# A change to a kernel

A Trainium2 kernel in Tile. Each change is traced through the code before it is run; then its result is given, and at the end why.

## The inputs

From the reference program:

~~~python
D_MODEL = 2048
BATCH = 1
SEQ = 256
DEPTH = 1
N_FOX_HEADS = 8
FOX_HEAD_DIM = D_MODEL // 16
FOX_WIDTH = N_FOX_HEADS * FOX_HEAD_DIM
N_MLSTM_HEADS = 4
MLSTM_V_DIM = D_MODEL // 8
MLSTM_QK_DIM = MLSTM_V_DIM // 2
MLSTM_WIDTH = N_MLSTM_HEADS * MLSTM_V_DIM
MLSTM_QK_WIDTH = N_MLSTM_HEADS * MLSTM_QK_DIM
MIX_WIDTH = FOX_WIDTH + MLSTM_WIDTH
CONV_WIDTH = 4
D_FF = ((8 * D_MODEL // 3 + 255) // 256) * 256
Q_BLOCK = 128
MLSTM_CHUNK = 64
N_ADA = 9
ALPHA = (2 * DEPTH) ** 0.25
BETA = (8 * DEPTH) ** -0.25
LN_EPS = 1e-5
COL_FOX_Q = 0
COL_FOX_K = COL_FOX_Q + FOX_WIDTH
COL_FOX_V = COL_FOX_K + FOX_WIDTH
COL_FOX_F = COL_FOX_V + FOX_WIDTH
COL_MLSTM_Q = COL_FOX_F + N_FOX_HEADS
COL_MLSTM_K = COL_MLSTM_Q + MLSTM_QK_WIDTH
COL_MLSTM_V = COL_MLSTM_K + MLSTM_QK_WIDTH
COL_MLSTM_I = COL_MLSTM_V + MLSTM_WIDTH
COL_MLSTM_F = COL_MLSTM_I + N_MLSTM_HEADS
COL_MLSTM_O = COL_MLSTM_F + N_MLSTM_HEADS
IN_WIDTH = COL_MLSTM_O + MLSTM_WIDTH
_drawn_inputs = setup_inputs
def setup_inputs(seed: int = 0) -> dict:
    key = jax.random.key(seed)
    ks = jax.random.split(key, 24)
    f32 = jnp.float32
    def nrm(k, shape, s):
        return jax.random.normal(k, shape, f32) * s
    D = D_MODEL
    return {
        'x': nrm(ks[0], (BATCH, SEQ, D), 1.0),
        'c': nrm(ks[1], (BATCH, D), 1.0),
        'w_ada': nrm(ks[2], (DEPTH, D, N_ADA * D), 0.1 * D ** -0.5),
        'b_ada': nrm(ks[3], (DEPTH, N_ADA * D), 0.01),
        'ffn1_w_in': nrm(ks[4], (DEPTH, D, 2 * D_FF), D ** -0.5),
        'ffn1_w_out': nrm(ks[5], (DEPTH, D_FF, D), BETA * D_FF ** -0.5),
        'ln1_g': 1.0 + nrm(ks[6], (DEPTH, D), 0.05),
        'ln1_b': nrm(ks[7], (DEPTH, D), 0.02),
        'w_in': nrm(ks[8], (DEPTH, D, IN_WIDTH), D ** -0.5),
        'fox_f_bias': jnp.linspace(1.0, 6.0, N_FOX_HEADS, dtype=f32)[None, :] + nrm(ks[9], (DEPTH, N_FOX_HEADS), 0.1),
        'mlstm_conv_w': nrm(ks[10], (DEPTH, CONV_WIDTH, 2 * MLSTM_QK_WIDTH), CONV_WIDTH ** -0.5),
        'mlstm_conv_b': nrm(ks[11], (DEPTH, 2 * MLSTM_QK_WIDTH), 0.02),
        'mlstm_i_bias': nrm(ks[12], (DEPTH, N_MLSTM_HEADS), 0.1),
        'mlstm_f_bias': jnp.linspace(3.0, 6.0, N_MLSTM_HEADS, dtype=f32)[None, :] + nrm(ks[13], (DEPTH, N_MLSTM_HEADS), 0.1),
        'mlstm_norm_g': 1.0 + nrm(ks[14], (DEPTH, MLSTM_WIDTH), 0.05),
        'w_out': nrm(ks[15], (DEPTH, MIX_WIDTH, D), BETA * MIX_WIDTH ** -0.5),
        'ln2_g': 1.0 + nrm(ks[16], (DEPTH, D), 0.05),
        'ln2_b': nrm(ks[17], (DEPTH, D), 0.02),
        'ffn2_w_in': nrm(ks[18], (DEPTH, D, 2 * D_FF), D ** -0.5),
        'ffn2_w_out': nrm(ks[19], (DEPTH, D_FF, D), BETA * D_FF ** -0.5),
        'ln3_g': 1.0 + nrm(ks[20], (DEPTH, D), 0.05),
        'ln3_b': nrm(ks[21], (DEPTH, D), 0.02),
    }
def setup_inputs(seed=0):
    import zlib
    import numpy as np
    out = dict(_drawn_inputs(seed))
    spreads = {}
    factors = {'b_ada': 5.098,
     'mlstm_conv_b': 7.331,
     'mlstm_i_bias': 200.0,
     'mlstm_norm_g': 6.076,
     'ln2_b': 2.802,
     'ln3_b': 2.772}
    for name, (base, spread) in spreads.items():
        noise = np.random.default_rng([zlib.crc32(name.encode()), seed]).standard_normal(out[name].shape)
        drawn = base * np.exp(spread * noise) if base else spread * noise
        out[name] = __import__('jax').numpy.asarray(drawn.astype(out[name].dtype))
    for name, factor in factors.items():
        out[name] = (out[name] * factor).astype(out[name].dtype)
    return out
~~~

## The kernel

This version passes the check below. Parts that the changes do not touch are left out, as marked.

~~~python
from contextlib import ExitStack, contextmanager
import concourse.bass as bass
import concourse.tile as tile
from concourse import mybir
from concourse._compat import with_exitstack
F32 = mybir.dt.float32
F32R = mybir.dt.float32r
AF = mybir.ActivationFunctionType
ALU = mybir.AluOpType
AX = mybir.AxisListType
PSUM = bass.MemoryType.PSUM
P = 128
T = 256
D = 2048
KD = D // P
DFF = 5632
KF = DFF // P
ALPHA = 2.0 ** 0.25
EPS = 1e-5
NFH = 8
NMH = 4
MV = 256
C_FQ, C_FK, C_FV = 0, 1024, 2048
C_MQ, C_MK, C_MV, C_MO = 3080, 3592, 4104, 5136
QK_SCALE = 128.0 ** -0.5
NEG = -1.0e30
# ... lines 27 to 34 left out
):
    nc = tc.nc
    V, S, G_, PE, SP = nc.vector, nc.scalar, nc.gpsimd, nc.tensor, nc.sync
    cst = ctx.enter_context(tc.tile_pool(name="cst", bufs=1))
    wp = ctx.enter_context(tc.tile_pool(name="wp", bufs=1))
    def gap(pool, nbytes, name):
        pool.tile([P, nbytes // 4], F32, tag=name, name=name)
    wp.tile([P, 4, 520], F32, tag="raw", bufs=3, name="raw_place")
    gap(wp, 320, "gap_hi")
    wp.tile([P, 1024], F32R, tag="hi", bufs=6, name="hi_place")
    wp.tile([P, 10], F32, tag="sums", bufs=4, name="sums_place")
    wp.tile([P, 2, 3], F32, tag="nm", bufs=4, name="nm_place")
    wp.tile([P, 1024], F32R, tag="lo", bufs=6, name="lo_place")
    ap = ctx.enter_context(tc.tile_pool(name="ap", bufs=1))
    sm = ctx.enter_context(tc.tile_pool(name="sm", bufs=2))
    pm = ctx.enter_context(tc.tile_pool(name="pm", bufs=5, space=PSUM))
    pa = ctx.enter_context(tc.tile_pool(name="pa", bufs=3, space=PSUM))
    def mm_tile(name):
        return pm.tile([P, 512], F32, tag="mm", name=name)
    def aux_tile(name):
        return pa.tile([P, 512], F32, tag="aux", name=name)
    ident = cst.tile([P, P], F32, name="ident")
# ... lines 57 to 59 left out
    tri = ap.tile([P, 2 * P], F32, tag="ahi", name="tri")
# ... lines 61 to 63 left out
    trir = cst.tile([P, 2 * P], F32R, name="trir")
# ... lines 65 to 67 left out
    crow = ap.tile([KD, P], F32, tag="alo", name="crow")
    SP.dma_start(crow, c[0].rearrange("(k p) -> k p", p=P))
    res = cst.tile([P, 2, D], F32, name="res")
    for a in range(2):
        SP.dma_start(res[:, a, :], x[0, a * P:(a + 1) * P, :])
    csil = cst.tile([P, KD], F32, name="csil")
# ... lines 74 to 76 left out
    bcol = cst.tile([P, 9, KD], F32, name="bcol")
    mhalf = cst.tile([P, 8], F32, name="mhalf")
    G_.memset(mhalf, -0.5)
    def load_bcol():
        brow = ap.tile([72, 2, P], F32, tag="ahi", name="brow")
        SP.dma_start(brow, b_ada[0].rearrange("(h r p) -> r h p", h=2, p=P))
        bps = aux_tile("bps")
        for i in range(2):
            PE.transpose(bps[:, i * 72:(i + 1) * 72], brow[:, i, :], ident[:72, :72])
        V.tensor_copy(bcol.rearrange("p v k -> p (v k)"), bps[:, :144])
        for v in (1, 4, 7):
            V.tensor_scalar_add(bcol[:, v, :], bcol[:, v, :], 1.0)
    gbias = cst.tile([P, 16], F32, name="gbias")
    hcol = cst.tile([P, 8, 6], F32, name="hcol")
    def load_mixer_smalls():
        hrow = ap.tile([6, 1024], F32, tag="acc", name="hrow")
# ... lines 93 to 106 left out
    def pinned():
        with ExitStack() as s:
            for i in pin.values():
                s.enter_context(tc.issue_after(i))
            yield
    def split(src, hi, lo):
        S.copy(hi, src)
        return V.tensor_tensor(out=lo, in0=src, in1=hi.bitcast(F32), op=ALU.subtract)
    scsh = cst.tile([P, 9, KD], F32, name="scsh")
    gate = cst.tile([P, D], F32, name="gate")
    def pair_cols(v, j):
        return w_ada[0, :, v * D:(v + 2) * D].rearrange("k (v n) -> k v n", v=2)[:, :, j * 512:(j + 1) * 512]
    def ada_acc(acc, raw, k):
        if k == 0:
            V.tensor_scalar_mul(acc, raw, csil[:, k:k + 1])
        else:
            V.scalar_tensor_tensor(out=acc, in0=raw, scalar=csil[:, k:k + 1], in1=acc,
                                   op0=ALU.mult, op1=ALU.add)
    def ada_split(acc, tag):
        ahi = ap.tile([P, 512], F32R, tag="ahi", name=f"ahi{tag}")
        alo = ap.tile([P, 512], F32R, tag="alo", name=f"alo{tag}")
        split(acc, ahi, alo)
        return ahi, alo
    def ada_sum(parts, tag):
        bc = aux_tile(f"bc{tag}")
        for i in range(2):
            PE.matmul(bc, onesr, parts[i], start=i == 0, stop=i == 1)
        return bc
    def ada_pair(v, js):
        for j in js:
            src = pair_cols(v, j)
            acc = ap.tile([P, 2, 512], F32, tag="acc", name=f"acc{v}_{j}")
            for k in range(KD):
                raw = ap.tile([P, 2, 512], F32, tag="araw", bufs=2, name=f"ar{v}_{j}_{k}")
# ... lines 141 to 143 left out
            for i in range(2):
# ... lines 145 to 148 left out
                dg = ap.tile([P, 4, P], F32, tag="alo", name=f"dg{v}_{j}_{i}")
# ... lines 150 to 154 left out
    def ada_gate(v, s):
        for j in range(2):
            c0 = v * D + j * 1024
            acc = ap.tile([P, 1024], F32, tag="acc", name=f"acc{v}_{j}")
            for k in range(KD):
                raw = ap.tile([P, 1024], F32, tag="araw", bufs=2, name=f"ar{v}_{j}_{k}")
# ... lines 161 to 175 left out
    PAUSE = 1
    def ada_queue(*parts):
        def gen():
            for p in parts:
                yield from p
                parts_done[0] += 1
                yield PAUSE
        ada_left["g"] = gen()
    parts_done = [0]
    owed = [0]
    def pump(n):
        owed[0] += n
        while owed[0] >= 1:
            with pinned():
                got = next(ada_left["g"], 0)
            if got is PAUSE:
                break
            owed[0] -= 1
    def need(n):
        while parts_done[0] < n and next(ada_left["g"], 0) != 0:
            owed[0] = 0
    def rsqrt(dst, vv):
        n = vv.shape[-1]
        gap(sm, n * 4, f"rq{n}")
        G_.tensor_tensor(out=dst, in0=vv, in1=mhalf[:, :n], op=ALU.pow)
    def together(*gens):
        gens = list(gens)
        while gens:
            gens = [g for g in gens if next(g, 0) is None]
    def row_std(mv, rs, st):
        V.bn_aggr(mv, st)
        yield
        V.tensor_scalar_add(mv[:, 1:2], mv[:, 1:2], EPS)
        yield
        rsqrt(rs, mv[:, 1:2])
        yield
    def small(n, tag, name):
        return (wp if tag == "sums" else sm).tile([P, n], F32, tag=tag, bufs=4, name=name)
    def stat_tile(tag):
        return sm.tile([P, 4, 6], F32, tag="st", bufs=6, name=f"st_{tag}")
    seq = [0]
    def ntag():
        seq[0] += 1
        return str(seq[0])
    def modulate_both(v, j, rs, xT):
        xf = npool.tile([P, 4, T], F32, tag="xf", name=f"xf{ntag()}")
# ... lines 222 to 242 left out
    def modulate_tile(v, a, k0, nk, rs, xT, xs=None, on_v=False):
        ts_ = slice(a * P, (a + 1) * P)
        n = npool.tile([P, nk * P], F32, tag="n", bufs=2, name=f"n_{ntag()}")
# ... lines 246 to 255 left out
        xf = npool.tile([P, nk, P], F32, tag="xf" if xs is None else "xe", bufs=2 if xs is None else 6,
# ... lines 257 to 271 left out
        yield V.tensor_tensor(out=lo, in0=xf, in1=hi.bitcast(F32), op=ALU.subtract)
    def new_xT(tag):
        return (xp.tile([P, KD, T], F32R, name=f"xhi_{tag}"), xp.tile([P, KD, T], F32R, name=f"xlo_{tag}"))
    def load_w(src, nk, w, name, by_parts=False, behind=None, into=None):
        raw = wp.tile([P, nk, w], F32, tag="raw", bufs=3, name=f"raw_{name}")
# ... lines 277 to 280 left out
        for q in range(nk // h):
# ... lines 282 to 293 left out
            hi = wp.tile([P, h, w], F32R, tag="hi", bufs=6, name=f"hi_{name}{q}")
            lo = wp.tile([P, h, w], F32R, tag="lo", bufs=6, name=f"lo_{name}{q}")
# ... lines 296 to 301 left out
    def mm3(o, ah, al, bh, bl, start, stop):
        PE.matmul(o, ah, bh, start=start, stop=False)
        PE.matmul(o, ah, bl, start=False, stop=False)
        PE.matmul(o, al, bh, start=False, stop=stop)
    def cols_form_a(src, c0, outs, xT, name, npump, halves=(0, 1)):
        xhi, xlo = xT
        for kh in halves:
            for k8, hi, lo in load_w(src[kh * 1024:(kh + 1) * 1024, c0:c0 + 256], 8, 256, f"{name}_{kh}"):
                k = kh * 8 + k8
                for f in range(2):
                    fs = slice(f * P, (f + 1) * P)
                    mm3(outs[f], hi[:, fs], lo[:, fs], xhi[:, k, :], xlo[:, k, :],
                        k == 8 * halves[0], k == 8 * halves[-1] + 7)
            npump()
    def ffn_in(w, xT, hT, j0, tag, npump):
        for j in range(j0, DFF // 256):
            ps = [mm_tile(f"gu_{tag}{j}_{f}") for f in range(2)]
            for gu in range(2):
                last = gu and j == DFF // 256 - 1
                cols_form_a(w, gu * DFF + j * 256, [p[:, gu * T:(gu + 1) * T] for p in ps], xT,
                            f"{tag}i{j}_{gu}", (lambda: None) if last else npump)
            for f in range(2):
                sg = sm.tile([P, T], F32, tag="sg", bufs=2, name=f"sg_{tag}{j}_{f}")
                S.activation(sg, ps[f][:, :T], AF.Silu)
                pin["h"] = V.tensor_tensor(out=hT[:, 2 * j + f, :], in0=sg, in1=ps[f][:, T:], op=ALU.mult).ins
        for _ in range(2):
            npump()
    def out_proj(w, rows, nk, tag, npump, finish, before=None, turned=False, spare=None):
        st = [stat_tile(f"{tag}{a}") for a in range(2)]
        nheld = 4 if spare else 3
        col = 0
        late = []
        def catch_up(n):
            while n and late:
                if next(late[0], 0) == 0:
                    late.pop(0)
                else:
                    n -= 1
        for width in (1024, 512, 512):
            nb, kn = width // 512, 2048 // width
            nu = nk // kn
            us = list(range(nu))
            if turned:
                us = us[nu // 2:] + us[nu // 4:nu // 2] + us[:nu // 4]
            ps = {(a, b): mm_tile(f"o_{tag}{col}{a}{b}") for b in range(nb) for a in range(2)}
            lastg = col + width == D
            held = []
            def products(a, args):
                ts_ = slice(a * P, (a + 1) * P)
                for k, hh, hl, hi, lo in args:
                    for b in range(nb):
                        mm3(ps[a, b], hh[:, ts_], hl[:, ts_], hi[:, b * 512:(b + 1) * 512],
                            lo[:, b * 512:(b + 1) * 512], k == us[0] * kn, k == us[-1] * kn + kn - 1)
            def add_up(a, ps=ps, col=col, bs=range(nb)):
                for b in bs:
                    cs = slice(col + b * 512, col + (b + 1) * 512)
                    r = res[:, a, cs]
                    V.tensor_tensor(out=ps[a, b], in0=ps[a, b], in1=gate[:, cs], op=ALU.mult)
                    yield
                    V.scalar_tensor_tensor(out=r, in0=r, scalar=ALPHA, in1=ps[a, b],
                                           op0=ALU.mult, op1=ALU.add)
                    yield
                    V.bn_stats(st[a][:, col // 512 + b, :], r)
                    yield
# ... lines 366 to 389 left out
            if lastg:
                catch_up(99)
                finish(lambda a: products(a, held), add_up, st)
            else:
                col += width
    def ln_params(g, b, tag):
        lg = lnp.tile([P, D], F32, tag="lg", name=f"lg_{tag}")
        lb = lnp.tile([P, D], F32, tag="lb", name=f"lb_{tag}")
        SP.dma_start(lg, g.to_broadcast([P, D]))
        SP.dma_start(lb, b.to_broadcast([P, D]))
        return lg, lb
# ... lines 401 to 440 left out
    def boundary(add_up, st, lgb, v, tag, xT, entry, nk, raws):
# ... lines 442 to 446 left out
        def w_hi():
            k = len(ws)
            hi = wp.tile([P, 1024], F32R, tag="hi", bufs=6, name=f"hi_{tag}e{k}")
            S.copy(hi, raws[k // 2][:, k % 2, :])
            ws.append((k, hi, wp.tile([P, 1024], F32R, tag="lo", bufs=6, name=f"lo_{tag}e{k}")))
        def w_lo(k):
            V.tensor_tensor(out=ws[k][2], in0=raws[k // 2][:, k % 2, :], in1=ws[k][1].bitcast(F32), op=ALU.subtract)
# ... lines 454 to 526 left out
            def first(a, j):
                r = res[:, a, j * 1024:(j + 1) * 1024]
                V.scalar_tensor_tensor(out=r, in0=r, scalar=mv[a][:, 0:1], in1=lgb[0][:, j * 1024:(j + 1) * 1024],
                                       op0=ALU.subtract, op1=ALU.mult)
            def second(a, c0, c1):
                r = res[:, a, c0:c1]
                V.scalar_tensor_tensor(out=r, in0=r, scalar=rs[a], in1=lgb[1][:, c0:c1], op0=ALU.mult, op1=ALU.add)
                SP.dma_start(out[0, a * P:(a + 1) * P, c0:c1], r)
# ... lines 535 to 547 left out
        def split_products(a, k, hi, lo, start, stop):
            ts_ = slice(a * P, (a + 1) * P)
            for b in range(2):
                bs = slice(b * 512, (b + 1) * 512)
                mm3(ps[a, b], xT[0][:, k, ts_], xT[1][:, k, ts_], hi[:, bs], lo[:, bs], start, stop)
# ... lines 553 to 566 left out
    def entry_of(load, got, u0, u1):
        for u in range(u0, u1):
            got[u] = []
            for item in load(u):
                got[u].append(item)
                yield
    R_F, R_IN, R_OUT, R_MX, R_A, R_B = 1.25, 1.2, 1, 1.42, 1.05, .6
    NP = 2
    right = dict(side="right")
    def at(rate):
        return lambda: pump(rate)
    NE = 24
    class Rows:
        def __init__(self, early, late):
            self.parts = early, late
        def __getitem__(self, key):
            p, f, t = key
            a, b = (f.start, f.stop) if isinstance(f, slice) else (f, f + 1)
            assert b <= NE or a >= NE
            r = self.parts[a >= NE][p, a % NE if a < NE else a - NE:b if b <= NE else b - NE, t]
            return r if isinstance(f, slice) else r[:, 0, :]
    hp = tc.alloc_tile_pool(name="hp1", bufs=1)
    h_late = hp.tile([P, KF - NE, T], F32, name="hT1b")
    h0 = [hp.tile([P, 2, T], F32R, name=f"h0_{i}") for i in range(2)]
    hp_early = tc.alloc_tile_pool(name="hp1e", bufs=1)
    hT = Rows(hp_early.tile([P, NE, T], F32, name="hT1a"), h_late)
    ep = tc.alloc_tile_pool(name="ep1", bufs=1)
    xp = tc.alloc_tile_pool(name="xp1", bufs=1, **right)
    npool = tc.alloc_tile_pool(name="np1", bufs=1, **right)
    xT = new_xT("f1")
    W1 = ffn1_w_in[0]
    def first_columns(j, acc, mb, ws, shifts=None):
        cps = aux_tile(f"cp{j}"), mm_tile(f"cq{j}")
        def column(q):
            cp = cps[q % 2][:, q:q + 2]
            qs = slice(q * P, (q + 1) * P)
            for v in range(2):
                if shifts is None:
                    PE.matmul(cp[:, v:v + 1], acc[:, v, qs], ones[:, 0:1], start=True, stop=True)
                elif v:
                    PE.matmul(cp[:, 1:2], acc[:, qs], ones[:, 0:1], start=True, stop=True)
                else:
                    PE.matmul(cp[:, 0:1], shifts[:, qs], ones[0:1, 0:1], start=True, stop=True)
            k = 4 * j + q
            V.tensor_tensor(out=scsh[:, 0:2, k:k + 1], in0=cp.unsqueeze(2), in1=bcol[:, 0:2, k:k + 1], op=ALU.add)
# ... lines 612 to 623 left out
    def first_ada0(ws):
# ... lines 625 to 627 left out
        shifts = ap.tile([P, 2, 512], F32, tag="acc", name="shifts")[0:1, 0, :]
        spots = [hT[:, 4 * i:4 * i + 4, :].rearrange("p f t -> p (f t)") for i in range(KF // 4)] + [gate[:, 1024:]]
        spots = [r.rearrange("p (v n) -> p v n", v=2) for r in spots]
        for k in range(KD):
            if k in (12, 13):
                raw = ap.tile([P, 2, 512], F32, tag="araw", bufs=2, name=f"ar0_0_{k}")
            elif k == 14:
                next(ws)
                raw = ep.tile([P, 2, 512], F32, tag="aw", name=f"ar0_0_{k}")
# ... lines 637 to 654 left out
    def first_ada(j):
        src = pair_cols(0, j)
        if j % 2:
            acc = ap.tile([P, 2, 512], F32, tag="acc", name=f"acc0_{j}")
        else:
            acc = gate[:, :1024].rearrange("p (v n) -> p v n", v=2)
        for k in range(KD):
            where, tag, n = (ep, "aw", 1) if k % 3 == 2 else (ap, "araw", 2)
            raw = where.tile([P, 2, 512], F32, tag=tag, bufs=n, name=f"ar0_{j}_{k}")
# ... lines 664 to 677 left out
    NS = 12
    def first_part(f0, f1):
        if f0 < KF:
            return hT[:, f0:f1, :]
        return gate[:, 1024 + (f0 - KF) * T:1024 + (f1 - KF) * T].rearrange("p (f t) -> p f t", t=T)
    def first_w(j, i):
        c0 = (i % 2) * DFF + i // 2 * 512
        for k, hi, lo in load_w(W1[j * 512:(j + 1) * 512, c0:c0 + 512], 4, 512, f"s{j}_{i}",
                                not i + j):
            yield 4 * j + k, hi, lo
    def first_in(j, i, ws):
# ... lines 689 to 697 left out
        for b, ps in enumerate(pss):
# ... lines 699 to 704 left out
            if j == 3 and gu:
                for f in range(f0, f0 + 2):
                    sg = sm.tile([P, T], F32, tag="sg", bufs=2, name=f"sgs{f}")
# ... lines 708 to 710 left out
    def ws_halves():
        it = first_w(0, 0)
        for _ in range(2):
            ws.extend(next(it) for _ in range(2))
            yield
# ... lines 716 to 739 left out
                    s.enter_context(tc.issue_after(x_cast[0]))
                    s.enter_context(tc.issue_after(pin["x"]))
                first_in(j, i, ws if i + j == 0 else first_w(j, i))
            for _ in range((2, 1, 2, 1, 2, 2, 1, 2, 1, 2, 1, 0)[i] if j < 3 else i not in (4, 9, 11)):
                with pinned():
                    next(fa, 0)
            if j == 3 and i > 2:
                pump(R_F)
    npool.release()
    ep.release()
    ffn_in(W1, xT, hT, NS, "f1", at(R_IN))
    xp.release()
    lnp = tc.alloc_tile_pool(name="ln1", bufs=1, **right)
    lgb = ln_params(ln1_g, ln1_b, "1")
    for t in ("hhi", "hlo"):
        lnp.tile([P, 2, T], F32R, tag=t, bufs=6, name=f"{t}_place")
    gap(lnp, 320, "gap_h")
    need(1)
    W = w_in[0]
    def mo_raw(u):
        raw = wp.tile([P, 2, 1024], F32, tag="raw", bufs=3, name=f"raw_mo{u}")
        SP.dma_start(raw, W[u * 256:(u + 1) * 256, C_MO:C_MO + 1024].rearrange("(k p) n -> p k n", p=P))
        return raw
    def mo_load(u):
        for k, hi, lo in load_w(W[u * 256:(u + 1) * 256, C_MO:C_MO + 1024], 2, 1024, f"mo_{u}", u == 3):
            yield 2 * u + k, hi, lo
    ent = {}
    def finish1(products, add_up, st):
        need(2)
        products(0)
        products(1)
        ent["dead"].release()
        hp.release()
        ent["xp"] = tc.alloc_tile_pool(name="xp2", bufs=1)
        gap(ent["xp"], 544, "gap_x")
        ent["np"] = tc.alloc_tile_pool(name="np2", bufs=1)
        ent["f"] = (add_up, st)
    def h_rows(k):
        if first:
            hhi, hlo = first.pop()
        else:
            hhi = lnp.tile([P, 2, T], F32R, tag="hhi", bufs=6, name=f"hh{ntag()}")
            hlo = lnp.tile([P, 2, T], F32R, tag="hlo", bufs=6, name=f"hl{ntag()}")
        split(hT[:, k:k + 2, :], hhi, hlo)
        return [(hhi[:, q, :], hlo[:, q, :]) for q in range(2)]
    first = [h0]
    def dead_rows():
        hp_early.release()
        ent["dead"] = dp = tc.alloc_tile_pool(name="dead", bufs=1)
        his, los = ([dp.tile([P, 2, 512], F32R, name=f"d{x}{q}") for q in range(2)] for x in ("hi", "lo"))
        for i in range(2):
            first.append([dp.tile([P, 2, T], F32R, name=f"d{x}{i}") for x in ("hh", "hl")])
        return [(his[q], [los[q]]) for q in range(2)]
    out_proj(ffn1_w_out[0], h_rows, KF, "f1", at(R_OUT), finish1, spare=dead_rows)
    xp, npool = ent["xp"], ent["np"]
    xT = new_xT("mx")
    raws = [mo_raw(u) for u in range(3)]
    mow = {}
    fence, _, xs, ws = boundary(*ent["f"], lgb, 3, "1", xT, entry_of(mo_load, mow, 3, 6), KD, raws)
    lnp.release()
    def sigmoid_table():
        q = sm.tile([P, 1], F32, tag="rq1", name="rq_table")
        tc.keep_in_program_order(S.activation(q, mhalf[:, :1], AF.Sigmoid))
    mps = {(a, b): mm_tile(f"mo{a}{b}") for a in range(2) for b in range(2)}
    with tc.issue_after(fence.ins):
        cols_1024(raws, xs, ws, mow, mo_load, mps, xT, at(R_MX), 0, 8, sigmoid_table)
    npool.release()
    xhi, xlo = xT
    mx = tc.alloc_tile_pool(name="mx", bufs=1, **right)
    yF = mx.tile([P, NFH, T], F32, tag="yF", name="yF")
    def m_tile(name, dt=F32):
        return mx.tile([P, 2, MV + 2], dt, tag="m", bufs=9, name=name)
    yM = [m_tile(f"yM{h}") for h in range(NMH)]
    og = [m_tile(f"og{h}") for h in range(NMH)]
    mask2 = mx.tile([P, 2 * P], F32, name="mask2")
    G_.memset(mask2, 0.0)
    G_.affine_select(out=mask2[:, P:], in_=mask2[:, P:], compare_op=ALU.is_ge, fill=NEG, base=0,
                     pattern=[[-1, P]], channel_multiplier=1)
    side = []
    done = set()
    def advance(n):
        for g in list(side):
            if n == 0:
                break
            got = next(g, 0)
            if got == 0:
                side.remove(g)
            n -= got is not True
    def until(names):
        while not done.issuperset(names):
            advance(NP)
    def step():
        pump(R_MX)
        advance(NP)
    def wait(names):
        while not done.issuperset(names):
            yield True
    emptied = [None]
    def cols_form_b(c0, col, ws, use, name):
        ps = {(a, b): mm_tile(f"b_{name}{col}{a}{b}") for b in range(len(ws)) for a in range(2)}
        cb = [sum(ws[:b]) for b in range(len(ws) + 1)]
        for u in range(4):
            for k4, hi, lo in load_w(W[u * 512:(u + 1) * 512, c0 + col:c0 + col + cb[-1]], 4, cb[-1],
                                     f"{name}{col}_{u}", behind=emptied[0] if u else None):
                k = u * 4 + k4
                for a in range(2):
                    ts_ = slice(a * P, (a + 1) * P)
                    for b in range(len(ws)):
                        bs = slice(cb[b], cb[b + 1])
                        mm3(ps[a, b][:, :ws[b]], xhi[:, k, ts_], xlo[:, k, ts_], hi[:, bs], lo[:, bs],
                            k == 0, k == KD - 1)
            step()
        for b in range(len(ws)):
            for a in range(2):
                emptied[0] = use(col + cb[b], a, ps[a, b], ws[b]).ins
    def log_sigmoid(dst, src):
        ab = sm.tile([P, 2, 12], F32, tag="ab", bufs=1, name="ab")
        V.scalar_tensor_tensor(out=ab, in0=src, scalar=-1.0, in1=src, op0=ALU.mult, op1=ALU.max)
        S.activation(ab, ab, AF.Exp, scale=-1.0)
        S.activation(ab, ab, AF.Ln, bias=1.0)
        V.tensor_scalar_min(dst, src, 0.0)
        V.tensor_tensor(out=dst, in0=dst, in1=ab, op=ALU.subtract)
    def cumsum_col(dst, lf, n, tag):
        ps = aux_tile(f"cc_{tag}")
        PE.matmul(ps[:, 0:n], triu1[:, :P], lf[:, 0, :], start=True, stop=True)
        PE.matmul(ps[:, n:2 * n], ones, lf[:, 0, :], start=True, stop=False)
        PE.matmul(ps[:, n:2 * n], triu1[:, :P], lf[:, 1, :], start=False, stop=True)
        V.tensor_copy(dst, ps[:, :2 * n].rearrange("p (a n) -> p a n", a=2))
    def form_a_four(c0, name, before_last=lambda: None):
        ps = [mm_tile(f"pr_{name}{i}") for i in range(2)]
        for u in range(4):
            if u == 3:
                before_last()
            for k4, hi, lo in load_w(W[u * 512:(u + 1) * 512, c0:c0 + 512], 4, 512, f"{name}{u}"):
                k = 4 * u + k4
                for f in range(4):
                    fs = slice(f * P, (f + 1) * P)
                    mm3(ps[f // 2][:, f % 2 * T:(f % 2 + 1) * T], hi[:, fs], lo[:, fs], xhi[:, k, :], xlo[:, k, :],
                        k + f % 2 == 0, k + f % 2 == KD)
            step()
        return [ps[f // 2][:, f % 2 * T:(f % 2 + 1) * T] for f in range(4)]
    gz = mx.tile([P, 2, 16], F32, name="gz")
    def use_fv(col, a, ps, w):
        wv = min(w, 1024 - col)
        out_ = S.copy(yF[:, col // P:(col + wv) // P, a * P:(a + 1) * P],
                      ps[:, :wv].rearrange("p (h n) -> p h n", n=P))
        if wv < w:
            out_ = S.copy(gz[:, a, 0:8], ps[:, wv:w])
            V.tensor_tensor(out=gz[:, a, 0:8], in0=gz[:, a, 0:8], in1=gbias[:, 0:8], op=ALU.add)
        return out_
    lg = mx.tile([P, 2, 12], F32, name="lg")
    ccol = mx.tile([P, 2, 12], F32, name="ccol")
    fcol, mcol = ccol[:, :, 0:8], ccol[:, :, 8:12]
    LO = 32
    nfrow = mx.tile([P, T], F32R, name="nfrow")
    ng = mx.tile([P, T], F32R, name="ng")
    lg2 = mx.tile([P, 2, LO + 8], F32, name="lg2")
    acol = mx.tile([P, 2, LO + 4], F32, name="acol")
    for t in (nfrow.bitcast(F32), ng.bitcast(F32), lg2, acol):
        G_.memset(t, 0.0)
    rowsel = mx.tile([P, 8], F32R, name="rowsel")
    V.tensor_tensor(out=rowsel, in0=ident[:, :8], in1=ident[:, LO:LO + 8], op=ALU.add)
    def sel(h):
        return rowsel[:, h:h + 1].to_broadcast([P, P])
    def fox_head(qs, h):
        yield from wait(["gates"])
        lps = aux_tile(f"lps{h}")
        s = mx.tile([P, 3 * P], F32, tag="s", bufs=2, name=f"s{h}")
        nm = wp.tile([P, 2, 3], F32, tag="nm", bufs=4, name=f"nm{h}")
        for qt in range(2):
            cs = slice(qt * P, P + qt * T)
            nk = P * (qt + 1)
            PE.matmul(lps[:, cs], qs[:, 0, qt * P:(qt + 1) * P], qs[:, 1, :nk], start=True, stop=False)
            PE.matmul(lps[:, cs], sel(h), nfrow[:, :nk], start=False, stop=True)
        cols = [slice(0, P), slice(P, 3 * P)]
        with tc.manual_schedule(engines={mybir.EngineType.DVE}):
            for qt, cs in enumerate(cols):
                V.scalar_tensor_tensor(out=s[:, cs], in0=lps[:, cs], scalar=fcol[:, qt, h:h + 1],
                                       in1=mask2[:, T - P * (qt + 1):], op0=ALU.add, op1=ALU.add)
            for qt, cs in enumerate(cols):
                V.tensor_reduce(out=nm[:, qt, 0:1], in_=s[:, cs], axis=AX.X, op=ALU.max, negate=True)
        for qt, cs in enumerate(cols):
            S.activation(s[:, cs], s[:, cs], AF.Exp, bias=nm[:, qt, 0:1], accum_out=nm[:, qt, 1:2])
        for qt, cs in enumerate(cols):
            V.reciprocal(nm[:, qt, 2:3], nm[:, qt, 1:2])
            S.mul(s[:, cs], s[:, cs], nm[:, qt, 2:3])
        done.add(f"qs{h}")
        yield
        tps = aux_tile(f"ptp{h}")
        for i in range(3):
            PE.transpose(tps[:, i * P:(i + 1) * P], s[:, i * P:(i + 1) * P], ident)
        if h in (2, 3):
            pT = mx.tile([P, 2, T + 4], F32, tag="u", bufs=2, name=f"pT{h}").rearrange("p a t -> p (a t)")
        else:
            pT = mx.tile([P, 3 * P], F32, tag="pT", bufs=2, name=f"pT{h}")
        S.copy(pT[:, :3 * P], tps[:, :3 * P])
        yield
        if h < 4:
            yield from wait(["fv0"])
        yps = aux_tile(f"yps{h}")
        PE.matmul(yps[:, :T], yF[:, h, :P], pT[:, :T], start=True, stop=False)
        PE.matmul(yps[:, P:T], yF[:, h, P:], pT[:, T:3 * P], start=False, stop=True)
        S.copy(yF[:, h, :], yps[:, :T])
        done.add(f"row{h}")
        yield
    for h in range(NMH):
        V.memset(yM[h][:, :, MV:], 1.0)
    def use_mv(col, a, ps, w):
        wv = min(w, 1024 - col)
        for i in range(0, wv, MV):
            out_ = S.copy(yM[(col + i) // MV][:, a, :MV], ps[:, i:i + MV])
        if wv < w:
            S.copy(gz[:, a, 12:16], ps[:, wv:wv + 4])
            out_ = S.copy(gz[:, a, 8:12], ps[:, wv + 4:w])
            V.tensor_tensor(out=gz[:, a, 8:12], in0=gz[:, a, 8:12], in1=gbias[:, 12:16], op=ALU.add)
            V.tensor_tensor(out=gz[:, a, 12:16], in0=gz[:, a, 12:16], in1=gbias[:, 8:12], op=ALU.add)
        return out_
    nacol = mx.tile([P, 2, 4], F32, name="nacol")
    em = mx.tile([P, 2, 4], F32, name="em")
    gp = [mx.tile([LO + 4, P + T], F32, name=f"gp{i}") for i in range(2)]
    def gates():
        log_sigmoid(lg, gz[:, :, 0:12])
        yield
        cumsum_col(ccol, lg, 12, "g")
        for i in (0, LO):
            V.tensor_copy(lg2[:, :, i:i + 8], lg[:, :, 0:8])
        ps = aux_tile("frow")
        PE.matmul(ps[:LO + 8, :T], lg2[:, 0, :], triu1, start=True, stop=False)
        PE.matmul(ps[:LO + 8, P:T], lg2[:, 1, :], triu1[:, :P], start=False, stop=True)
        S.mul(nfrow[:LO + 8], ps[:LO + 8, :T], -1.0)
        low = nfrow[LO:LO + 8]
        V.scalar_tensor_tensor(out=low, in0=ps[LO:LO + 8, :T], scalar=-1.0, in1=low.bitcast(F32),
                               op0=ALU.mult, op1=ALU.subtract)
        for i in (0, LO):
            V.tensor_tensor(out=acol[:, :, i:i + 4], in0=gz[:, :, 12:16], in1=mcol, op=ALU.subtract)
        V.tensor_scalar_mul(nacol, acol[:, :, 0:4], -1.0)
        yield
        aps = aux_tile("aps")
        for a in range(2):
            PE.transpose(aps[:LO + 4, a * P:(a + 1) * P], acol[:, a, :], ident)
        for i in range(2):
            V.memset(gp[i][:, :P], 0.0)
        V.tensor_scalar_max(gp[0][:, P:], aps[:LO + 4, :T], 0.0)
        for i in range(8):
            sh = 1 << i
            V.tensor_tensor(out=gp[(i + 1) % 2][:, P:], in0=gp[i % 2][:, P:],
                            in1=gp[i % 2][:, P - sh:P + T - sh], op=ALU.max)
        S.copy(ng[:LO + 4], gp[0][:, P:])
        low = ng[LO:LO + 4]
        V.tensor_tensor(out=low, in0=gp[0][LO:, P:], in1=low.bitcast(F32), op=ALU.subtract)
        for _ in range(4):
            yield
        gps = aux_tile("gps")
        for a in range(2):
            PE.transpose(gps[:, a * 4:(a + 1) * 4], gp[0][:4, P + a * P:P + (a + 1) * P], ident[:4, :4])
        V.tensor_tensor(out=em, in0=mcol, in1=gps[:, :8].rearrange("p (a n) -> p a n", a=2), op=ALU.add)
        S.activation(em, em, AF.Exp, scale=-1.0)
        done.add("gates")
        yield
    def conv_part(us, os_, i):
        for h, o in enumerate(os_):
            hc = hcol[:, 4 * i + h, :]
            u, y = us[h // 2][:, h % 2, :], o[:, i, :]
            S.activation(y, u[:, 4:4 + T], AF.Identity, bias=hc[:, 4:5], scale=hc[:, 3:4])
            for jj in range(3):
                V.scalar_tensor_tensor(out=y, in0=u[:, 1 + jj:1 + jj + T], scalar=hc[:, jj:jj + 1], in1=y,
                                       op0=ALU.mult, op1=ALU.add)
            if h % 2:
                yield
        for o in os_:
            S.activation(o[:, i, :], o[:, i, :], AF.Silu)
            if i:
                S.mul(o[:, 1, :], o[:, 1, :], QK_SCALE)
        if i:
            q = sm.tile([P, 1], F32, tag="rq1", name="rq_exp")
            S.activation(q, os_[3][:, 1, 0:1], AF.Exp, scale=0.0)
        done.add(f"conv{i}")
        yield
    ss = mx.tile([P, 2, NMH], F32, name="ss")
    def hm(h):
        return yM[h][:, :, :MV]
    def mlstm_head(o, h):
        yield from wait(["gates", "conv1"])
        qm, km = o[:, 0, :], o[:, 1, :]
        gb = aux_tile(f"gb{h}")
        sps = [aux_tile(f"sps{h}")[:, :T], gb[:, T:T + P]]
        dm = mx.tile([P, T + P], F32, tag="dm", bufs=2, name=f"dm{h}")
        PE.matmul(gb[:, :T], sel(h), ng, start=True, stop=True)
        for i in range(2):
            PE.matmul(sps[i], km[:, i * P:(i + 1) * P], qm[:, i * P:], start=True, stop=True)
        for i in range(2):
            d = dm[:, i * T:T + i * P]
            S.activation(d, gb[:, i * P:T], AF.Relu, bias=nacol[:, i, h:h + 1])
            S.activation(d, d, AF.Exp, scale=-1.0)
            V.tensor_tensor(out=d[:, :P], in0=d[:, :P], in1=triu1[:, :P], op=ALU.mult)
            V.tensor_tensor(out=d, in0=sps[i], in1=d, op=ALU.mult)
        done.add(f"o{h}")
        yield
        yield True
        nps = [aux_tile(f"nps{h}{tt}") for tt in range(2)]
        for tt in range(2):
            PE.matmul(nps[tt][:, :MV + 1], dm[:, tt * P:(tt + 1) * P], yM[h][:, 0, :MV + 1],
                      start=True, stop=tt == 0)
        PE.matmul(nps[1][:, :MV + 1], dm[:, T:], yM[h][:, 1, :MV + 1], start=False, stop=True)
        for tt in range(2):
            dn = sm.tile([P, 2], F32, tag="dn", bufs=4, name=f"dn{h}{tt}")
            V.scalar_tensor_tensor(out=dn[:, 0:1], in0=nps[tt][:, MV:MV + 1], scalar=-1.0, in1=em[:, tt, h:h + 1],
                                   op0=ALU.mult, op1=ALU.max)
            V.tensor_tensor(out=dn[:, 0:1], in0=nps[tt][:, MV:MV + 1], in1=dn[:, 0:1], op=ALU.max)
            V.reciprocal(dn[:, 1:2], dn[:, 0:1])
            S.mul(hm(h)[:, tt, :], nps[tt][:, :MV], dn[:, 1:2])
            S.activation(nps[tt][:, :MV], hm(h)[:, tt, :], AF.Square, accum_out=ss[:, tt, h:h + 1])
        done.add(f"head{h}")
        yield
    rr = mx.tile([P, 8], F32, name="rr")
    def mlstm_rms():
        yield from wait([f"head{h}" for h in range(NMH)])
        V.tensor_scalar(out=ss, in0=ss, scalar1=1.0 / MV, scalar2=EPS, op0=ALU.mult, op1=ALU.add)
        rsqrt(rr, ss.rearrange("p a n -> p (a n)"))
        done.add("rms")
        yield
    m_parts = {}
    def mlstm_out(h):
        yield from wait(["rms"])
        for tt in range(2):
            o = og[h][:, tt, :MV]
            V.scalar_tensor_tensor(out=o, in0=hm(h)[:, tt, :], scalar=rr[:, tt * 4 + h:tt * 4 + h + 1],
                                   in1=o, op0=ALU.mult, op1=ALU.mult)
        yield
        yp = aux_tile(f"ytp{h}")
        for tt in range(2):
            for b in range(2):
                PE.transpose(yp[:, b * T + tt * P:b * T + (tt + 1) * P],
                             og[h][:, tt, b * P:(b + 1) * P], ident)
        his, los = (m_tile(f"y{i}_{h}", F32R) for i in "hl")
        for b in range(2):
            hi, lo = m_parts[h, b] = his[:, b, :MV], los[:, b, :MV]
            y, g = yp[:, b * T:(b + 1) * T], hcol[:, 2 * h + b, 5:6]
            S.activation(hi, y, AF.Copy, scale=g)
            V.scalar_tensor_tensor(out=lo, in0=y, scalar=g, in1=hi.bitcast(F32), op0=ALU.mult, op1=ALU.subtract)
            done.add(f"row{8 + 2 * h + b}")
        yield
    for a in range(2):
        for h in range(NMH):
            emptied[0] = S.activation(og[h][:, a, :MV], mps[a, h // 2][:, h % 2 * MV:(h % 2 + 1) * MV],
                                      AF.Sigmoid).ins
    cols_form_b(C_FV, 512, [256, 264], use_fv, "fv")
    cols_form_b(C_MV, 512, [256, 264], use_mv, "mv")
    side.append(gates())
    cols_form_b(C_MV, 0, [512], use_mv, "mv")
    def new_qk(name, before):
        until(before)
        return mx.tile([P, 2, T], F32, tag="qk", bufs=4, name=name)
    def fox_heads(h0, name, before):
        qs = {}
        def queries():
            for h in range(h0, h0 + 4):
                qs[h] = new_qk(f"qs{h}", before(h))
                S.mul(qs[h][:, 0, :], psq[h - h0], QK_SCALE)
        psq = form_a_four(C_FQ + h0 * P, f"f{name}")
        psk = form_a_four(C_FK + h0 * P, f"f{name}k", queries)
        for h in range(h0, h0 + 4):
            S.copy(qs[h][:, 1, :], psk[h - h0])
            side.append(fox_head(qs[h], h))
    fox_heads(4, "b", lambda h: ())
    for i, c0 in enumerate((C_MQ, C_MK)):
        ps = form_a_four(c0, f"m{i}")
        if i:
            until(["conv0"])
        us = [mx.tile([P, 2, T + 4], F32, tag="u", bufs=2, name=f"u_{i}_{h}") for h in range(2)]
        for u in us:
            V.memset(u[:, :, 0:4], 0.0)
        for h in range(NMH):
            S.copy(us[h // 2][:, h % 2, 4:], ps[h])
        if i == 0:
            os_ = [new_qk(f"o_{h}", [f"qs{h + 4}"]) for h in range(NMH)]
        side.append(conv_part(us, os_, i))
    side += [mlstm_head(o, h) for h, o in enumerate(os_)]
    side.append(mlstm_rms())
    side += [mlstm_out(h) for h in range(NMH)]
    fox_heads(0, "a", lambda h: [f"o{h}"])
    cols_form_b(C_FV, 0, [512], use_fv, "fv")
    done.add("fv0")
    xp.release()
    lnp = tc.alloc_tile_pool(name="ln2", bufs=1)
    lgb = ln_params(ln2_g, ln2_b, "2")
    def before(k):
        until([f"row{i}" for i in (k, k + 1)])
        if k == 2:
            need(4)
    gap(lnp, 224, "gap_y")
    yhi, ylo = (lnp.tile([P, NFH, T], F32R, name=f"y{i}") for i in ("hi", "lo"))
    def y_rows(k):
        if k >= 8:
            return [m_parts[(k - 8) // 2, b] for b in range(2)]
        hi, lo = yhi[:, k:k + 2, :], ylo[:, k:k + 2, :]
        if f"parts{k}" not in done:
            split(yF[:, k:k + 2, :], hi, lo)
            done.add(f"parts{k}")
        return [(hi[:, q, :], lo[:, q, :]) for q in range(2)]
    W2 = ffn2_w_in[0]
    def gu_raw(u):
        raw = wp.tile([P, 2, 2, 512], F32, tag="raw", bufs=3, name=f"raw_gu{u}")
        src = W2[u * 256:(u + 1) * 256, :].rearrange("k (g n) -> k g n", g=2)[:, :, :512]
        for k in range(2):
            SP.dma_start(raw[:, k], src[k * P:(k + 1) * P])
        return raw.rearrange("p k g n -> p k (g n)")
    def gu_load(u):
        raw = gu_raw(u)
        for k in range(2):
            hi = wp.tile([P, 1024], F32R, tag="hi", bufs=6, name=f"hi_gu{u}{k}")
            lo = wp.tile([P, 1024], F32R, tag="lo", bufs=6, name=f"lo_gu{u}{k}")
            for b in range(2):
                bs = slice(b * 512, (b + 1) * 512)
                split(raw[:, k, bs], hi[:, bs], lo[:, bs])
            yield 2 * u + k, hi, lo
    def finish2(products, add_up, st):
        products(0)
        products(1)
        mx.release()
        ent["xp"] = tc.alloc_tile_pool(name="xp3", bufs=1, **right)
        ent["np"] = tc.alloc_tile_pool(name="np3", bufs=1, **right)
        ent["f"] = (add_up, st)
    def dead_heads():
        hi = mx.tile([P, 2, 2, 512], F32R, tag="yF", name="yw")
        lo = [mx.tile([P, 1, 512], F32R, tag="qk", bufs=4, name=f"yw{k}") for k in range(4)]
        return [(hi[:, q], lo[2 * q:2 * q + 2]) for q in range(2)]
    out_proj(w_out[0], y_rows, KD, "mx", step, finish2, before, True, dead_heads)
    xp, npool = ent["xp"], ent["np"]
    xT = new_xT("f2")
    raws = [gu_raw(u) for u in range(3)]
    guw = {}
    fence, mr2, xs, ws = boundary(*ent["f"], lgb, 6, "2", xT, entry_of(gu_load, guw, 3, 4), 8, raws)
    lnp.release()
    gups = {(a, g): mm_tile(f"ge{g}{a}") for a in range(2) for g in range(2)}
    with tc.issue_after(fence.ins):
        cols_1024(raws, xs, ws, guw, gu_load, gups, xT, at(R_A), 0, 4)
    npool.release()
    hp = tc.alloc_tile_pool(name="hp2", bufs=1)
    hT = hp.tile([P, KF, T], F32, name="hT2")
    first.append([hp.tile([P, 2, T], F32R, name=f"h1_{i}") for i in range(2)])
    npool = tc.alloc_tile_pool(name="np4", bufs=1, **right)
    def part(a, g):
        i = 36 + 4 * a + 2 * g
        return hT[:, i:i + 2, :].rearrange("p f t -> p (f t)")
    for a in range(2):
        for g in range(2):
            S.copy(part(a, g), gups[a, g])
    def half_in(j, kh, tag):
        ps = [mm_tile(f"{tag}{j}_{f}") for f in range(2)]
        for gu in range(2):
            cols_form_a(W2, gu * DFF + j * 256, [p[:, gu * T:(gu + 1) * T] for p in ps], xT,
                        f"{tag}{j}_{gu}", at(R_B if kh else R_A), (kh,))
        return ps
    def late_features(i, n):
        need(n)
        mb = modulate_both(6, i, mr2, xT)
        next(mb)
        return mb
    for j in range(2, 10):
        if j == 8:
            for _ in mb:
                pass
        if j == 7:
            mb = late_features(2, 5)
        ps = half_in(j, 0, "fh")
        for f in range(2):
            i = 2 * j + f
            S.copy(hT[:, i, :], ps[f][:, :T])
            S.copy(hT[:, i + 16, :], ps[f][:, T:])
    mb = late_features(3, 6)
    gups = {(a, g): mm_tile(f"gf{g}{a}") for a in range(2) for g in range(2)}
    cols_1024([], {}, [], {}, gu_load, gups, xT, at(R_B), 4, 8, lambda: [None for _ in mb])
    for a in range(2):
        for g in range(2):
            V.tensor_tensor(out=part(a, g), in0=part(a, g), in1=gups[a, g], op=ALU.add)
        S.activation(part(a, 0), part(a, 0), AF.Silu)
        V.tensor_tensor(out=part(a, 0), in0=part(a, 0), in1=part(a, 1), op=ALU.mult)
    for j in range(2, 10):
        ps = half_in(j, 1, "fs")
        if j == 2:
            for a in range(2):
                tp = aux_tile(f"tpe{a}")
                for q in range(4):
                    PE.transpose(tp[:, q * P:(q + 1) * P], part(a, 0)[:, q * P:(q + 1) * P], ident)
                S.copy(hT[:, 0:4, a * P:(a + 1) * P], tp.rearrange("p (k t) -> p k t", k=4))
        for f in range(2):
            i = 2 * j + f
            g, u = hT[:, i, :], hT[:, i + 16, :]
            V.tensor_tensor(out=g, in0=g, in1=ps[f][:, :T], op=ALU.add)
            V.tensor_tensor(out=u, in0=u, in1=ps[f][:, T:], op=ALU.add)
            sg = sm.tile([P, T], F32, tag="sg", bufs=2, name=f"sgf{i}")
            S.activation(sg, g, AF.Silu)
            V.tensor_tensor(out=g, in0=sg, in1=u, op=ALU.mult)
    npool.release()
    ffn_in(W2, xT, hT, 10, "f2", at(R_B))
    need(7)
    xp.release()
    lnp = tc.alloc_tile_pool(name="ln3", bufs=1, **right)
    lgb = ln_params(ln3_g, ln3_b, "3")
    for t in ("hhi", "hlo"):
        lnp.tile([P, 2, T], F32R, tag=t, bufs=6, name=f"{t}_place")
    gap(lnp, 320, "gap_h")
    def finish3(products, add_up, st):
        to_out(products, add_up, st, lgb)
    out_proj(ffn2_w_out[0], h_rows, KF, "f2", at(R_B), finish3)
    hp.release()
    lnp.release()
_INS = ['x', 'c', 'w_ada', 'b_ada', 'ffn1_w_in', 'ffn1_w_out', 'ln1_g', 'ln1_b', 'w_in', 'fox_f_bias',
        'mlstm_conv_w', 'mlstm_conv_b', 'mlstm_i_bias', 'mlstm_f_bias', 'mlstm_norm_g', 'w_out',
        'ln2_g', 'ln2_b', 'ffn2_w_in', 'ffn2_w_out', 'ln3_g', 'ln3_b']
_OUTS = [((1, 256, 2048), 'float32')]
def kernel(**inputs):
    import numpy as _np
    import concourse.bacc as _bacc
    import concourse.tile as _tile
    from concourse import mybir as _mybir
    from concourse.bass_utils import run_bass_kernel_spmd as _run
    nc = _bacc.Bacc("TRN2", target_bir_lowering=False, num_devices=1)
    arrays, args = {}, []
    for name in _INS:
        a = _np.ascontiguousarray(inputs[name])
        arrays[f"in_{name}_dram"] = a
        args.append(nc.dram_tensor(f"in_{name}_dram", a.shape, _mybir.dt.from_np(a.dtype), kind="ExternalInput").ap())
    for i, (shape, dtype) in enumerate(_OUTS):
        dt = _mybir.dt.from_np(_np.dtype(dtype))
        args.append(nc.dram_tensor(f"out_{i}_dram", shape, dt, kind="ExternalOutput").ap())
    with _tile.TileContext(nc) as tc:
        layer_kernel(tc, *args)
    r = _run(nc, [arrays], core_ids=[0])
    return r.results[0]["out_0_dram"]
~~~

## The check

Each version is built for the chip and then run in the instruction-level simulator with its race detector on. The run must end, and the outputs must be finite and agree with the reference within bounds. A version can fail by a data race, a semaphore race, a deadlock, NaN or inf, wrong values, a read of memory that it has not written, or a refusal by the build. The simulator fills memory that was never written with NaN and refuses most reads of bytes that still belong to an earlier tile. Tile gives a tile its slot at its first write; tiles of one tag take their slots in the order in which the code first writes them, while other ready work may be reordered; a deadlock over slots is found when the kernel is built.

## Change 1, to the kernel above

~~~diff
--- before.py
+++ after.py
@@ -904,7 +904,7 @@
     def fox_head(qs, h):
         yield from wait(["gates"])
         lps = aux_tile(f"lps{h}")
-        s = mx.tile([P, 3 * P], F32, tag="s", bufs=2, name=f"s{h}")
+        s = mx.tile([P, 3 * P], F32, tag="s", bufs=4, name=f"s{h}")
         nm = wp.tile([P, 2, 3], F32, tag="nm", bufs=4, name=f"nm{h}")
         for qt in range(2):
             cs = slice(qt * P, P + qt * T)
@@ -931,7 +931,7 @@
         if h in (2, 3):
             pT = mx.tile([P, 2, T + 4], F32, tag="u", bufs=2, name=f"pT{h}").rearrange("p a t -> p (a t)")
         else:
-            pT = mx.tile([P, 3 * P], F32, tag="pT", bufs=2, name=f"pT{h}")
+            pT = mx.tile([P, 3 * P], F32, tag="pT", bufs=3, name=f"pT{h}")
         S.copy(pT[:, :3 * P], tps[:, :3 * P])
         yield
         if h < 4:
@@ -1101,7 +1101,6 @@
         for h in range(h0, h0 + 4):
             S.copy(qs[h][:, 1, :], psk[h - h0])
             side.append(fox_head(qs[h], h))
-    fox_heads(4, "b", lambda h: ())
     for i, c0 in enumerate((C_MQ, C_MK)):
         ps = form_a_four(c0, f"m{i}")
         if i:
@@ -1112,12 +1111,14 @@
         for h in range(NMH):
             S.copy(us[h // 2][:, h % 2, 4:], ps[h])
         if i == 0:
-            os_ = [new_qk(f"o_{h}", [f"qs{h + 4}"]) for h in range(NMH)]
+            os_ = [new_qk(f"o_{h}", ()) for h in range(NMH)]
         side.append(conv_part(us, os_, i))
     side += [mlstm_head(o, h) for h, o in enumerate(os_)]
     side.append(mlstm_rms())
     side += [mlstm_out(h) for h in range(NMH)]
-    fox_heads(0, "a", lambda h: [f"o{h}"])
+    NP = 3
+    fox_heads(4, "b", lambda h: [f"o{h - 4}"])
+    fox_heads(0, "a", lambda h: [f"qs{h + 4}"])
     cols_form_b(C_FV, 0, [512], use_fv, "fv")
     done.add("fv0")
     xp.release()
~~~

### Trace

1. The diff, hunk by hunk.
 - Tag `s` in pool `mx` goes from `bufs=2` to `bufs=4`.
 - Tag `pT` in `mx` goes from 2 to 3.
 - `fox_heads(4, ...)` is removed from before the conv loop.
 - The `os_` tiles (tag `qk`, 4 slots) are taken with an empty `before`.
 - `NP` is rebound to 3. Heads 4..7 then run after the mLSTM generators are queued, taking `qk` slots behind `o{h-4}`. Heads 0..3 take theirs behind `qs{h+4}`.

2. Growth of `mx`: `s` is 384*4 = 1536 bytes, so two more slots add 3072, and one more `pT` adds 1536. That is +4608 bytes. Does it fit?

3. `mx` now, in bytes per partition: yF 8192, m 9*2064 = 18576, mask2 1024, gz 128, lg 96, ccol 96, nfrow 1024, ng 1024, lg2 320, acol 288, rowsel 32, s 6144, pT 4608, nacol 32, em 32, gp 3072, ss 32, qk 8192, u 2*2080 = 4160, dm 3072, rr 32. The sum is 60176; it was 55568.

4. Pools open beside it, counting printed tiles only.
 - `wp`: raw 24960, gap 320, hi 24576, sums 160, nm 96, lo 24576, together 74688.
 - `ap`: ahi 2048, alo 2048, acc 4096, araw 8192, together 16384.
 - `cst`: ident 512, trir 1024, res 16384, csil 64, bcol 576, mhalf 32, gbias 64, hcol 192, scsh 576, gate 8192, together 27616.
 - `sm`: sg 2048, st 576, ab 96, dn 32, at least 2752.
 - `xp2`: two tiles of 16*256*4 = 16384 plus gap 544, together 33312. `xp.release()` comes only after the last `cols_form_b`.

5. The lower bound is 74688+16384+27616+2752+33312+60176 = 214928. The Trainium skill's SBUF page gives 224 KiB less 16 KiB of descriptor scratch, about 208 KiB, which is 212992. The excess is at least 1936 bytes. Before the change the same sum is 210320, which fits.

6. Is 212992 a believable limit for this code? In the last phase `hp2` holds 45056+4096 and `ln3` holds 16384+24576+320. With the base of 121440 that gives 211872, again just below 212992. The passing layout fits that ceiling, so the new total is over.

7. Tag `qk`: o_0..o_3 take the four slots. qs4 waits for `o0`, added after the `sps` matmuls are traced, and qs0 waits for `qs4`. Every reuse is traced after the old reads, so this closes.

8. Tag `u`: `until(["conv0"])` precedes the second pair. pT2 and pT3 come after conv1, which `o0` requires. Closed.

9. `NP = 3` against `dm` (`bufs=2`). `gates` gets 4 calls in `cols_form_b(C_MV, 0, ...)` and 4 in form m0; its eighth ends it. conv0 gets 4 in form m1 and ends. Then `side` = conv1, four heads, rms, four outs.
 - Steps 1 and 2: conv1 only; the others yield True.
 - Step 3: conv1 adds `conv1` (n=2), head 0 takes dm0 (n=1), head 1 takes dm1 (n=0).
 - Step 4: conv1 ends (n=2), heads 0 and 1 return the bare `yield True` uncounted, head 2 takes dm2 and head 3 takes dm3.

10. At step 4 the `nps` matmuls reading dm0 are not yet traced. Can they be scheduled ahead? Aux has 3 slots, and its order is gb2, sps2, gb3, sps3, then nps00. gb2 and sps2 are freed only by operations that write dm2. dm2 needs dm0 freed, and dm0 needs nps00 and nps01. gb3 takes the third slot, sps3 finds none, and nps00 stands behind it. This is a cycle. With `NP = 2`, head 0's second part came in the same step as head 2's first part and before it, so two slots were enough.

11. Fox heads: three fronts can hold three `s` tiles and three `pT` tiles, within the new counts. No further fault appears there. `load_w` and other left-out lines are not needed for any of this.

12. Two faults are met at the build, whichever way the simulator would go. The space excess follows from tile sizes alone, before any ordering of instructions. The slot cycle arises when the traced work is scheduled. The overflow ranks first, so the forecast is a refusal for space, with the `dm`/`aux` deadlock as the alternative if the layout had somewhat more room than about 208 KiB.

Verdict before the run: the build refuses it (chance of passing: 3 in 100).

### Result

The version was refused by the build.

~~~text
ValueError: Not enough space for pool "mx" with 58.90625 kb per partition, max_allocated=0 in MemoryType.SB. There was 56 kb per partition left
  Pool allocated at kernel.py:808
  line 1269, in kernel: layer_kernel(tc, *args)
~~~

## Trying a fix

Steps 2 to 5 found the fault: pool "mx" asks 58.90625 kb (60320 bytes) against 56 kb, 2976 too many of the added 4608. Only 1632 may stay, too little for step 10's `dm` slots, so `NP = 3` and its `s` and `pT` slots go; the new order stays.

~~~diff
--- before.py
+++ after.py
@@ -905,5 +905,5 @@
         yield from wait(["gates"])
         lps = aux_tile(f"lps{h}")
-        s = mx.tile([P, 3 * P], F32, tag="s", bufs=4, name=f"s{h}")
+        s = mx.tile([P, 3 * P], F32, tag="s", bufs=2, name=f"s{h}")
         nm = wp.tile([P, 2, 3], F32, tag="nm", bufs=4, name=f"nm{h}")
         for qt in range(2):
@@ -932,5 +932,5 @@
             pT = mx.tile([P, 2, T + 4], F32, tag="u", bufs=2, name=f"pT{h}").rearrange("p a t -> p (a t)")
         else:
-            pT = mx.tile([P, 3 * P], F32, tag="pT", bufs=3, name=f"pT{h}")
+            pT = mx.tile([P, 3 * P], F32, tag="pT", bufs=2, name=f"pT{h}")
         S.copy(pT[:, :3 * P], tps[:, :3 * P])
         yield
@@ -1117,5 +1117,4 @@
     side.append(mlstm_rms())
     side += [mlstm_out(h) for h in range(NMH)]
-    NP = 3
     fox_heads(4, "b", lambda h: [f"o{h - 4}"])
     fox_heads(0, "a", lambda h: [f"qs{h + 4}"])
~~~

`mx` returns to 55712 bytes against 57344. With `NP` at 2, head 0's `nps` matmuls are traced before head 2 takes a `dm` slot, and head 1's before head 3. At most two `s` and two `pT` tiles are held, and each `qk` reuse follows the old reads. The remaining risk is the new order itself: a slot or PSUM wait that the space error hid, or one resting on left-out lines. That risk looks small. Chance of passing: 86 in 100.

The patched version passed the check.

The run confirms that the pool fits and the new order works with two fronts; the patched version was not run on a chip. The patch cures the space fault but gives up `NP = 3` and its extra slots. Removing the `NP = 3` line frees no bytes; it answers step 10's cycle, which no run tested alone.

## Why change 1 failed

The pool's slots, each rounded up to 32 bytes, must together fit in the bytes left per partition, and the message gives both totals. The printed `mx` tiles, so rounded, add up exactly to the size that the message names.

Before the change, two `s` slots and two `pT` slots kept the pool 1632 bytes under that room. One more slot of 1536 would have fitted, but the change added three.

On a chip. The build refuses this version, so no program exists and nothing reaches a chip.

The trace in hindsight. The forecast was right. Steps 2 to 5 decided it by adding up the pools.

Step 3: "9*2064 = 18576" should be 9*2080 = 18720, so "60176" is 60320 and "55568" is 55712. The same rounding makes step 4's "sums 160" 256, "nm 96" 128 and "dn 32" 128. The true excess, 2976, is consistent with "at least 1936".

Step 6's 208 KiB ceiling is plausible but not stated by the message.

The `dm`/`aux` cycle of steps 9 and 10 agrees with the printed code, but was not run, since the build stopped earlier.

To carry over. When a change raises `bufs` in a nearly full SBUF pool, add up every slot of that pool, each rounded up to 32 bytes, together with the SBUF pools open beside it, before tracing any order.
